# Hybrid layer: chunked recurrence, convolution, spatial gating, gated output projection

A Trainium2 kernel in Tile, and a series of changes to it. Each change is traced through the code, then its result is given.

The kernel normalises the input, projects it with F32R weight pairs in two halves of 1024 tokens, and parks the prepared recurrence, convolution and gating operands in DRAM tiles. Generators merged by a heap in `run` set the priorities of that first phase. In the second phase PE keeps the written order: `chain` steps through 32 chunks of 64 tokens, and each `fill` between its stages runs the forced generators of that frame mixed with filler from `fq`, first `tail` and later one `outgemm` per 128 tokens. PSUM has two slots each for tags "z", "m" and "c", and the SBUF tags drawn through `new` have the counts in `BUFS`. Tracked dependencies and slot releases order the engines, so a tile that waits for a slot can stall PE at its first write.

## The inputs

The reference program's inputs, by name, type and shape:

~~~text
x: float32 [1, 2048, 1024]
p: float32 [1, 1, 2048, 256]
pre_norm_g: float32 [1, 1024]
w_in: float32 [1, 1024, 3712]
sgu_ln_g: float32 [1, 256]
sgu_ln_b: float32 [1, 256]
sgu_w: float32 [1, 4, 128, 128]
sgu_b: float32 [1, 4, 128]
conv_w: float32 [1, 31, 256]
conv_b: float32 [1, 256]
conv_ln_g: float32 [1, 256]
conv_ln_b: float32 [1, 256]
pw_w: float32 [1, 256, 256]
pw_b: float32 [1, 256]
shift_mu: float32 [1, 1664]
w0: float32 [1, 512]
w_up: float32 [1, 64, 512]
a0: float32 [1, 512]
a_up: float32 [1, 64, 512]
k_k: float32 [1, 512]
k_a: float32 [1, 512]
r_k: float32 [1, 8, 64]
lnx_g: float32 [1, 512]
lnx_b: float32 [1, 512]
w_out: float32 [1, 1024, 1024]
post_norm_g: float32 [1, 1024]
ple_w: float32 [1, 256, 1024]
ple_gate_w: float32 [1, 1024, 1024]
ple_gate_b: float32 [1, 1024]
~~~

## The kernel

This version passes the check below. Parts that the changes do not touch are left out, as marked.

~~~python
import heapq
import math
from collections import defaultdict, deque
from contextlib import ExitStack
import concourse.bass as bass
import concourse.tile as tile
from concourse import mybir
from concourse.masks import make_identity
from concourse._compat import with_exitstack
F32 = mybir.dt.float32
F32R = mybir.dt.float32r
AF = mybir.ActivationFunctionType
ALU = mybir.AluOpType
AX = mybir.AxisListType
T = 2048
D = 1024
HT = 1024
DECAY = math.exp(-0.5)
RMS_EPS = 1e-6
LN_EPS = 1e-5
GN_EPS = 64e-5
V_PRE, V_MU, V_W0, V_A0, V_KK, V_KA, V_RK, V_LG, V_LB = 0, 8, 21, 25, 29, 33, 37, 41, 45
V_CB, V_CG, V_CBB, V_PB, V_SG, V_CW = 49, 51, 53, 55, 57, 59
V_N = 59 + 62
BUFS = {"L": 11, "mk": 7, "inv": 6, "w": 6, "jk": 1, "pg": 1, "ri": 1, "yc": 2, "yn": 1, "h": 2}
@with_exitstack
def hybrid_kernel(ctx, tc, x, x_t, w_in, vecs, wup, pw_w, sgu_wt, sgu_lnb, sgu_b,
                  w_out, post_g, p_t, ple_w, gate_w, gate_b, out):
    nc = tc.nc
    sb = ctx.enter_context(tc.tile_pool(name="sb", bufs=1))
    psp = ctx.enter_context(tc.tile_pool(name="ps", bufs=1, space=bass.MemoryType.PSUM))
    dr = ctx.enter_context(tc.tile_pool(name="dr", bufs=1, space=bass.MemoryType.DRAM))
    ab_s = dr.tile([4, 128, T], F32, name="ab_s")
    ar_s = dr.tile([32, 128, 4, 128], F32, name="ar_s")
    bk_s = dr.tile([32, 128, 4, 2, 64], F32, name="bk_s")
    v_s = dr.tile([T, 2, 4, 64], F32, name="v_s")
    bo_s = dr.tile([4, 128, T], F32, name="bo_s")
    sg_s = dr.tile([4, 128, T], F32, name="sg_s")
    mx_s = dr.tile([T, D], F32, name="mx_s")
    uid = [0]
    def nm(s):
        uid[0] += 1
        return f"{s}{uid[0]}"
    def new(tag, shape=(128, 1024), dt=F32):
        return sb.tile(list(shape), dt, tag=tag, bufs=BUFS[tag], name=nm(tag))
    def at(v):
        tc.cur_priority = int(v * 1000)
    def run(streams):
        heap = []
        for i, g in enumerate(streams):
            heapq.heappush(heap, (next(g), i, g))
        while heap:
            t, i, g = heapq.heappop(heap)
            at(t)
            try:
                heapq.heappush(heap, (next(g), i, g))
            except StopIteration:
                pass
    def zps():
        return psp.tile([128, 1024], F32, tag="z", bufs=2, name=nm("z"))
    def mps(shape=(128, 512), tag="m"):
        return psp.tile(list(shape), F32, tag=tag, bufs=2, name=nm(tag))
    epsr = sb.tile([128, 3], F32, name="epsr")
# ... lines 64 to 66 left out
    warm = sb.tile([128, 1], F32, name="warm")
    nc.scalar.activation(warm, epsr[:, 0:1], AF.Sqrt)
    ident = sb.tile([128, 128], F32, name="ident")
    make_identity(nc, ident)
    ones64 = sb.tile([128, 128], F32R, name="ones64")
    onesm = sb.tile([128, 128], F32R, name="onesm")
    mask = sb.tile([128, 128], F32, name="mask")
# ... lines 74 to 79 left out
    for lo in (0, 64):
        nc.gpsimd.affine_select(out=mask[lo:lo + 64, 0:64], in_=mask[lo:lo + 64, 0:64],
                                compare_op=ALU.is_gt, fill=0.0, base=0,
                                pattern=[[1, 64]], channel_multiplier=-1)
        nc.gpsimd.affine_select(out=mask[lo:lo + 64, 64:128], in_=mask[lo:lo + 64, 64:128],
                                compare_op=ALU.is_ge, fill=0.0, base=0,
                                pattern=[[1, 64]], channel_multiplier=-1)
    rst = new("inv", (128, 16, 65))
    nc.gpsimd.memset(rst, 1.0)
    nc.gpsimd.memset(rst[:, :, 0:1], 0.0)
    unit = sb.tile([128, 60], F32, name="unit")
# ... lines 91 to 103 left out
    vc = sb.tile([128, V_N], F32, name="vc")
    nc.scalar.copy(vc, vps)
    om = sb.tile([128, 17], F32, name="om")
# ... lines 107 to 110 left out
    def col(i):
        return vc[:, i:i + 1]
# ... lines 113 to 142 left out
    zl = sb.tile([128, 13], F32, name="zl")
    halo = sb.tile([128, 2, 30], F32, name="halo")
    nc.gpsimd.memset(halo, 0.0)
    pc = sb.tile([128, 32, 4], F32, name="pc")
    def rstd(dst, src, scale, eps_col, n):
        nc.scalar.activation(dst, src, AF.Sqrt, scale=scale, bias=epsr[:, eps_col:eps_col + 1])
        nc.vector.reciprocal(dst, dst)
    def norm_h(g):
        xt = []
        if g == 0:
            for i in range(4):
# ... lines 154 to 158 left out
                rs = sb.tile([128, 2], F32, tag="rs1", bufs=2, name=nm("rs"))
# ... lines 160 to 165 left out
        ssq = sb.tile([128, 4], F32, tag="ssq", bufs=2, name=nm("ssq"))
# ... lines 167 to 170 left out
        rs = sb.tile([128, 4], F32, tag="rs", bufs=2, name=nm("rs"))
# ... lines 172 to 186 left out
    def parts(src, eng):
        hl = [new("mk", dt=F32R) for _ in range(2)]
        nc.scalar.copy(hl[0], src)
        eng.tensor_tensor(out=hl[1], in0=src, in1=hl[0], op=ALU.subtract)
        return hl
    def sums(ps, ones, hls, sl):
        n = 0
        for hl in hls:
            for t in hl:
                nc.tensor.matmul(ps, lhsT=ones, rhs=t[:, sl], start=(n == 0), stop=(n == 2 * len(hls) - 1))
                n += 1
    def recip(t):
        for g in range(4):
            nc.vector.reciprocal(t[:, g * 256:(g + 1) * 256], t[:, g * 256:(g + 1) * 256])
    def build_h(xr, t):
        h = new("h", (128, 2, 8, 512), F32R)
        if len(xr) == 4:
            for i, xi in enumerate(xr):
                sl = slice(i * 128, (i + 1) * 128)
                for b in range(2):
                    at(t + 0.1 * i + 0.05 * b)
                    k4 = slice(4 * b, 4 * b + 4)
                    xb = xi.rearrange("p (k t) -> p k t", t=128)[:, k4]
                    tp = mps((128, 4, 128))
                    for k in range(4):
                        nc.tensor.transpose(tp[:, k, :], xb[:, k], ident)
                    nc.vector.tensor_tensor(out=xb, in0=tp, in1=vc[:, V_PRE + 4 * b:V_PRE + 4 * b + 4].unsqueeze(2)
                                            .to_broadcast([128, 4, 128]), op=ALU.mult)
                    nc.scalar.copy(h[:, 0, k4, sl], xb)
                    nc.vector.tensor_tensor(out=h[:, 1, k4, sl], in0=xb, in1=h[:, 0, k4, sl], op=ALU.subtract)
            return h
        xt, rb, eng = xr
        for k in range(8):
            at(t + 0.05 * k)
            eng.tensor_tensor(out=xt[k], in0=xt[k], in1=rb, op=ALU.mult)
            nc.scalar.activation(h[:, 0, k, :], xt[k], AF.Identity, scale=col(V_PRE + k))
            nc.vector.scalar_tensor_tensor(out=h[:, 1, k, :], in0=xt[k], scalar=col(V_PRE + k),
                                           in1=h[:, 0, k, :], op0=ALU.mult, op1=ALU.subtract)
        return h
    def load_w(*cts, tag="w"):
        wrs = [new(tag) for _ in cts]
        for wr, ct in zip(wrs, cts):
            nc.sync.dma_start(out=wr, in_=w_in[ct])
        r = []
        for wr in wrs:
            ws = [new("w", dt=F32R) for _ in range(2)]
            nc.scalar.copy(ws[0], wr)
            nc.gpsimd.tensor_tensor(out=ws[1], in0=wr, in1=ws[0], op=ALU.subtract)
            r.append(ws)
        return r if len(cts) > 1 else r[0]
    def gemm1(z, ws, h, g):
        n = 0
        for k in range(8):
            for a, b in ((0, 0), (0, 1), (1, 0)):
                nc.tensor.matmul(z[:, g * 512:(g + 1) * 512], lhsT=ws[a][:, k * 128:(k + 1) * 128],
                                 rhs=h[:, b, k, :], start=(n == 0), stop=(n == 23))
                n += 1
                yield 0.216
    def gemm(z, ws, h, g):
        for _ in gemm1(z, ws, h, g):
            pass
    def gemm_t(z, ws, h, first):
        def product(i, a, b, k, start, stop):
            nc.tensor.matmul(z[:, i * 256:(i + 1) * 256], lhsT=h[:, b, k, i * 128:(i + 1) * 128],
                             rhs=ws[k // 4][a][:, (k % 4) * 256:(k % 4 + 1) * 256], start=start, stop=stop)
        if first:
            for i in range(4):
                for n, (a, b) in enumerate(((0, 0), (0, 1), (1, 0))):
                    for k in range(8):
                        product(i, a, b, k, n == 0 and k == 0, n == 2 and k == 7)
            return
        for j in range(2):
            for k in range(8):
                for n, (i, a, b) in enumerate((i, a, b) for a, b in ((0, 0), (0, 1), (1, 0)) for i in (j, j + 2)):
                    product(i, a, b, k, k == 0 and n < 2, k == 7 and n > 3)
    def shift(j, half, z, tag="L"):
        o = new(tag)
        nc.scalar.activation(o, z, AF.Identity, scale=om[:, j:j + 1])
        nc.vector.scalar_tensor_tensor(out=o[:, 1:], in0=z[:, :HT - 1], scalar=col(V_MU + j), in1=o[:, 1:],
                                       op0=ALU.mult, op1=ALU.add)
        if half == 1:
            nc.vector.scalar_tensor_tensor(out=o[:, 0:1], in0=zl[:, j:j + 1], scalar=col(V_MU + j),
                                           in1=o[:, 0:1], op0=ALU.mult, op1=ALU.add)
        else:
            nc.scalar.copy(zl[:, j:j + 1], z[:, HT - 1:HT])
        return o
    def ch(t):
        return t.rearrange("p (c s) -> p c s", s=64)
    ORDER = [2, 8, 3, 6, 24, 9, 7, 12, 16, 13, 20, 17, 21, 4, 14, 0, 18, 22, 15, 19, 5, 23, 1, 10, 11, 25, 26, 27, 28]
    NG = len(ORDER)
    NT = 6
    LORD = [2, 3] + [ct for ct in ORDER if ct not in (2, 3)]
    TG = {ct: i for i, ct in enumerate(ORDER)}
    W, Z, H, X = {}, {}, {}, {}
    XO = ((-1, -0.94, -0.92, -0.88, -0.86), (-0.84, -0.83, -0.82, -0.81, -0.8))
    def s_weights():
        for half in range(2):
            for n, ct in enumerate(LORD):
                if half == 0 and n < 3:
                    yield -0.95
                    if n == 0:
                        W[0, 2], W[0, 3] = load_w(2, 3, tag="inv")
                    elif n == 2:
                        yield -0.93
                        W[0, ct] = load_w(ct, tag="inv")
                elif half == 0 or n < NG - NT + 2:
                    yield half * NG + n - 2.5
                    W[half, ct] = load_w(ct, tag="inv" if n == 2 else "w")
    def s_x():
        for half in range(2):
            b0 = half * (NG - 3.5)
            for g in range(2):
                ng = norm_h(2 * half + g)
                for t in XO[g]:
                    yield b0 + t
                    next(ng, None)
    def s_gemm():
        for half in range(2):
            b0 = half * NG
            yield b0 - 0.79
            H[2 * half] = build_h(X[2 * half], b0 - 1)
            H[2 * half + 1] = build_h(X[2 * half + 1], b0 - 0.4)
            n = 0
            while n < (NG if half == 0 else NG - NT):
                two = half == 0 and n == NG - 2
                yield b0 + n
                cts = ORDER[n:n + 2] if two else ORDER[n:n + 1]
                for ct in cts:
                    Z[half, ct] = zps()
                if cts[0] in (2, 3):
                    gemm_t(Z[half, cts[0]], [W[half, 2], W[half, 3]], H[2 * half + cts[0] - 2],
                           half == 0 and cts[0] == 2)
                    n += 1
                    continue
                for g in range(2):
                    at(b0 + n + (g if two else 0))
                    for ct in cts:
                        gemm(Z[half, ct], W[half, ct], H[2 * half + g], g)
                n += len(cts)
    def s_lora(half, st):
        b0 = half * NG
        yield b0 + TG[24] + 0.1
        zz = Z[half, 24]
        at(b0 + TG[24] - 5)
        o = shift(12, half, zz, "mk")
        nc.scalar.activation(o[0:64, :], o[0:64, :], AF.Tanh)
        st["wa"] = []
        for j, tag in enumerate(("pg", "mk")):
            wa = new(tag, dt=F32R)
            hi, lo = slice(64 * j, 64 * j + 64), slice(64 - 64 * j, 128 - 64 * j)
            nc.scalar.copy(wa[hi], o[hi])
            nc.gpsimd.tensor_tensor(out=wa[lo], in0=o[hi], in1=wa[hi], op=ALU.subtract)
            st["wa"].append(wa)
# ... lines 340 to 368 left out
        def lora(ps, j):
            sl, hi = slice(g * 512, (g + 1) * 512), slice(64 * j, 64 * j + 64)
            nc.tensor.matmul(ps, lhsT=wup_h[:, j, p * 128:(p + 1) * 128], rhs=wa[j][:, sl], start=True, stop=False)
            nc.tensor.matmul(ps, lhsT=wup_l[hi, p * 128:(p + 1) * 128], rhs=wa[j][hi, sl], start=False, stop=True)
# ... lines 373 to 450 left out
    def silu_c(half, p):
        sg = new("pg")
        nc.scalar.activation(sg, Z[half, 25 + p], AF.Silu)
        nc.sync.dma_start(out=sg_s[p, :, half * HT:half * HT + HT], in_=sg)
    def s_silu(half):
        for p in range(4):
            b = half * NG + TG[25 + p]
            yield b + 0.1
            at(b - 5)
            silu_c(half, p)
    def s_sgu(half, st):
# ... lines 462 to 464 left out
        mv = sb.tile([128, 8, 2], F32, tag="mv", bufs=2, name=nm("mv"))
        for g in range(2):
# ... lines 467 to 469 left out
            rs2 = sb.tile([128, 4], F32, tag="rs2", bufs=2, name=nm("rs2"))
            for i in range(4):
                bst = sb.tile([128, 6], F32, tag="st", bufs=4, name=nm("st"))
# ... lines 473 to 502 left out
    def s_pw(half, st):
        b0 = half * NG
        t0 = half * HT
        yield b0 + NG - 8.5
        cv = [st["cv", ct] for ct in range(2)]
        hls = [parts(c, nc.vector) for c in cv]
        for g in range(2):
            sl = slice(g * 512, (g + 1) * 512)
            mp = mps()
            sums(mp, onesm, hls, sl)
            for ct in range(2):
                nc.vector.tensor_tensor(out=cv[ct][:, sl], in0=cv[ct][:, sl], in1=mp, op=ALU.subtract)
        yield b0 + NG - 7.6
        hls = []
        for ct in range(2):
            sq = new("mk")
            nc.scalar.activation(sq, cv[ct], AF.Square)
            hls.append(parts(sq, nc.vector))
        rb = new("mk")
        for g in range(2):
            sl = slice(g * 512, (g + 1) * 512)
            vp = mps()
            sums(vp, onesm, hls, sl)
            nc.scalar.activation(rb[:, sl], vp, AF.Sqrt, bias=epsr[:, 1:2])
        yield b0 + NG - 7.0
        recip(rb)
        for ct in range(2):
# ... lines 530 to 536 left out
                for _ in pw_out(half, ct, st):
                    pass
    def pw_in(half, ct, st):
        st["gb", ct] = gb = new("pg")
        nc.scalar.activation(gb, Z[half, 10 + ct], AF.Silu)
    def pw_out(half, ct, st):
        gb = st["gb", ct]
        for g in range(2):
            sl = slice(g * 512, (g + 1) * 512)
            pp = mps(tag="c")
            for k in range(2):
                nc.tensor.matmul(pp, lhsT=pw_t[:, k, ct * 128:(ct + 1) * 128], rhs=st["cv", k][:, sl],
                                 start=(k == 0), stop=(k == 1))
                yield 0.86
            nc.vector.scalar_tensor_tensor(out=gb[:, sl], in0=pp, scalar=col(V_PB + ct), in1=gb[:, sl],
                                           op0=ALU.add, op1=ALU.mult)
        nc.sync.dma_start(out=ab_s[2 + ct, :, half * HT:half * HT + HT], in_=gb)
    S = []
    S += [s_weights(), s_x(), s_gemm(), s_silu(0), s_const()]
    for half in range(2):
        st = {}
        S += [s_lora(half, st), s_conv(half, 0, st), s_conv(half, 1, st)]
        S += [s_prep(half, p, st) for p in range(4)]
        S += [s_sgu(half, st), s_pw(half, st)]
    def split(dst_hi, dst_lo, src):
        nc.scalar.copy(dst_hi, src)
        nc.vector.tensor_tensor(out=dst_lo, in0=src, in1=dst_hi, op=ALU.subtract)
    run(S)
    P2 = 2 * NG - NT
    wo = []
    def load_wo(k):
        if k % 4 == 0:
            wo.append(new("h", (128, 2, 4, 1024), F32R))
        wr = new("w")
        nc.sync.dma_start(out=wr, in_=w_out[k * 128:(k + 1) * 128, :])
        nc.scalar.copy(wo[-1][:, 0, k % 4, :], wr)
        nc.vector.tensor_tensor(out=wo[-1][:, 1, k % 4, :], in0=wr, in1=wo[-1][:, 0, k % 4, :], op=ALU.subtract)
    def tail():
        cts = ORDER[NG - NT:]
        for n, ct in enumerate(cts[:-2]):
            z = Z[1, ct] = zps()
            for g in range(2):
                yield from gemm1(z, W[1, ct], H[2 + g], g)
            if ct < 12:
                pw_in(1, ct - 10, st)
                yield from pw_out(1, ct - 10, st)
            else:
                silu_c(1, ct - 25)
            if n + 2 < NT:
                W[1, cts[n + 2]] = load_w(cts[n + 2])
        for ct in cts[-2:]:
            Z[1, ct] = zps()
        for g in range(2):
            for ct in cts[-2:]:
                yield from gemm1(Z[1, ct], W[1, ct], H[2 + g], g)
                if g == 1:
                    silu_c(1, ct - 25)
            for k in range(4):
                load_wo(4 * g + k)
        pg.append(new("pg"))
        nc.sync.dma_start(out=pg[0], in_=post_g.partition_broadcast(128))
    fq = deque()
    now = [0]
    forced = defaultdict(list)
    def mix(gens, budget=0.0):
        f = now[0]
        used = owed = 0.0
        for g in gens:
            for c in g:
                used += c
                owed += MIX * c
                if owed > 0.4:
                    for c in pad(owed):
                        used += c
                        owed -= c
        for _ in pad(budget - used):
            pass
    def fill(budget):
        at(P2 + 0.4 * now[0])
        mix(forced.pop(now[0], []), budget)
        now[0] += 1
    def pad(t):
        f = now[0]
        while fq and t > 0 and fq[0][0] <= f:
            try:
                c = next(fq[0][1])
                t -= c
                yield c
            except StopIteration:
                fq.popleft()
    def wait(t):
        yield from pad(t)
    def hot():
        at(P2 + 0.4 * now[0] - 8)
    def load_chunk(u, s, i):
        if i == 0:
            u.update({"ar": [], "bt": [], "bk": [], "mk": []})
        c = 2 * s + i
        arbt = new("L", (128, 2, 4, 128))
# ... lines 636 to 639 left out
        nc.sync.dma_start(out=bk, in_=bk_s[c].rearrange("p q k s -> p q (k s)"))
        u["ar"].append(arbt[:, 0])
        u["bt"].append(arbt[:, 1])
        u["bk"].append(bk)
    def load_v(u, s):
        c = 2 * s
        uv2 = new("L", (128, 2, 2, 256))
        for par in range(2):
            lo = 64 * par
            if c == 0:
                nc.gpsimd.memset(uv2[lo:lo + 64, 0, par, :], 0.0)
            lo = 64 - lo
            for k in range(2):
                nc.sync.dma_start(out=uv2[lo:lo + 64, k, par, :],
                                  in_=v_s[(c + k) * 64:(c + k + 1) * 64, par].rearrange("t q d -> t (q d)"))
        u["uv"] = [uv2[:, 0], uv2[:, 1]]
    def scores(u, i, tag="m"):
        if i == 0:
            u["e"] = new("inv", (128, 4, 8, 32))
        gd = u["e"][:, 0]
        ar, bk, bt = u["ar"][i], u["bk"][i], u["bt"][i]
        mk = new("mk", (128, 2, 4, 128))
        u["mk"].append(mk)
        sp = [mps((128, 4, 128), t) for t in ("m", tag)]
        for par in range(2):
            lo = 64 * par
            for p in range(4):
                nc.tensor.matmul(sp[par][:, p, :], lhsT=bk[lo:lo + 64, p, :], rhs=ar[lo:lo + 64, p, :],
                                 start=True, stop=True)
                yield 0.27
        for par in range(2):
            nc.vector.tensor_tensor(out=mk[:, par], in0=sp[par],
                                    in1=mask.unsqueeze(1).to_broadcast([128, 4, 128]), op=ALU.mult)
        for q in range(4):
            par, s0 = q // 2, 32 * (q % 2)
            nc.scalar.copy(gd[32 * q:32 * q + 32, 4 * i:4 * i + 4, :], mk[32 * q:32 * q + 32, par, :, s0:s0 + 32])
        tp = mps((128, 4, 128))
        for p in range(4):
            nc.tensor.transpose(tp[:, p, :], bk[:, p, :], ident)
            yield 0.22
        nc.scalar.copy(bt, tp)
    def inverse(u, s):
        gd, tmp, td, tn = [u["e"][:, i] for i in range(4)]
        ml = new("inv", (128, 32, 32))
        nc.vector.transpose(out=ml.rearrange("l t s -> l (t s)"),
                            in_=gd.rearrange("p c t -> p t c").unsqueeze(2).to_broadcast([128, 32, 4, 8]))
        tl = gd
        nc.vector.tensor_copy(out=tl, in_=tinit)
        if s % 2 == 0:
            tts[0] = new("inv", (128, 2, 8, 64))
        u["tt"] = tt = tts[0][:, s % 2]
        for q in (1, 3):
            nc.gpsimd.memset(tt[32 * q:32 * q + 32, :, 0:32], 0.0)
        for i in range(2):
            for par in range(2):
                lo = 64 * par
                mk, ar = u["mk"][i], u["ar"][i]
                nc.gpsimd.tensor_copy(out=tt[lo:lo + 32, 4 * i:4 * i + 4, 32:64], in_=mk[lo:lo + 32, par, :, 32:64])
                nc.gpsimd.tensor_copy(out=mk[lo:lo + 64, par, :, 0:64], in_=ar[lo:lo + 64, :, 0:64])
        for m in range(31, 0, -1):
            j0 = m // 4
            nj = 8 - j0
            nc.vector.tensor_tensor(out=tmp[:, :nj, :m], in0=tl[:, j0:, m:m + 1].to_broadcast([128, nj, m]),
                                    in1=ml[:, m, :m].unsqueeze(1).to_broadcast([128, nj, m]), op=ALU.mult)
            nc.vector.tensor_tensor(out=tl[:, j0:, :m], in0=tl[:, j0:, :m], in1=tmp[:, :nj, :m], op=ALU.add)
        nc.vector.transpose(out=td.rearrange("p c (j d) -> p j d c", d=4), in_=tl.rearrange("l j s -> l (j s)"))
        nc.vector.transpose(out=tn.rearrange("p c t -> p (c t)"), in_=td.rearrange("p c t -> p (c t)"))
        for q in range(4):
            s0 = 32 * (q % 2)
            nc.scalar.copy(tt[32 * q:32 * q + 32, :, s0:s0 + 32], td[32 * q:32 * q + 32])
    def below1(u):
        tn = u["e"][:, 3]
        zp = mps((128, 8, 32))
        for cp in range(8):
            for par in range(2):
                lo = 64 * par
                nc.tensor.matmul(zp[lo + 32:lo + 64, cp, :], lhsT=u["tt"][lo:lo + 32, cp, 32:64],
                                 rhs=tn[lo:lo + 32, cp, :], start=True, stop=True, tile_position=(lo, lo + 32))
        zs = u["e"][:, 1]
        for par in range(2):
            lo = 64 * par + 32
            nc.scalar.copy(zs[lo:lo + 32], zp[lo:lo + 32])
        yield 0.6
    def below2(u):
        zs, td, tt = u["e"][:, 1], u["e"][:, 2], u["tt"]
        tp = mps((128, 8, 32))
        for cp in range(8):
            for par in range(2):
                lo = 64 * par
                nc.tensor.matmul(tp[lo:lo + 32, cp, :], lhsT=zs[lo + 32:lo + 64, cp, :],
                                 rhs=td[lo + 32:lo + 64, cp, :], start=True, stop=True, tile_position=(lo + 32, lo))
        for par in range(2):
            lo = 64 * par
            nc.scalar.copy(tt[lo:lo + 32, :, 32:64], tp[lo:lo + 32])
        yield 0.6
    def chain(s, u, i, state, yc):
        c = 2 * s + i
        ar, uv, mk, bt = u["ar"][i], u["uv"][i], u["mk"][i], u["bt"][i]
        hot()
        ru = mps((128, 2, 256), tag="c")
        rp, up = ru[:, 0], ru[:, 1]
        for p in range(4):
            for par in range(2):
                lo = 64 * par
                o = rp[lo:lo + 64, p * 64:(p + 1) * 64]
                nc.tensor.matmul(o, lhsT=mk[:, par, p, 0:64], rhs=uv[:, par, p * 64:(p + 1) * 64],
                                 start=True, stop=True)
        rc = ring[:, c % 2]
        nc.vector.tensor_copy(out=rc, in_=rp)
        fill(BUD + 0.0)
        hot()
        tt = u["tt"]
        for p in range(4):
            for par in range(2):
                lo = 64 * par
                nc.tensor.matmul(up[lo:lo + 64, p * 64:(p + 1) * 64], lhsT=tt[lo:lo + 64, 4 * i + p, :],
                                 rhs=rc[lo:lo + 64, p * 64:(p + 1) * 64], start=True, stop=True)
        nc.scalar.copy(uv[0:64, 0, :], up[0:64, :])
        nc.scalar.copy(uv[64:128, 1, :], up[64:128, :])
        fill(BUD + 0.125)
        hot()
        sy = mps((128, 2, 4, 64), tag="c")
        sp, yp = sy[:, 0], sy[:, 1]
        st2 = ring[:, 2 + (c + 1) % 2]
        if c < 31:
            for p in range(4):
                for par in range(2):
                    lo = 64 * par
                    nc.tensor.matmul(sp[lo:lo + 64, p, :], lhsT=bt[:, p, lo:lo + 64],
                                     rhs=uv[:, par, p * 64:(p + 1) * 64], start=True, stop=True)
            sv = st2.rearrange("p (q d) -> p q d", d=64)
            decay = pc[:, c, :].unsqueeze(2).to_broadcast([128, 4, 64])
            nc.vector.tensor_tensor(out=sv, in0=sp, in1=state.rearrange("p (q d) -> p q d", d=64), op=ALU.add)
            nuv = u["uv"][1] if i == 0 else U[s + 1]["uv"][0]
            for par in range(2):
                hi = slice(64 * par, 64 * par + 64)
                nc.vector.tensor_tensor(out=nuv[hi, par, :].rearrange("p (q d) -> p q d", d=64), in0=sv[hi],
                                        in1=decay[hi], op=ALU.mult)
            nc.gpsimd.tensor_tensor(out=sv, in0=sv, in1=decay, op=ALU.mult)
        fill(BUD + -1.0)
        hot()
        for p in range(4):
            for par in range(2):
                lo = 64 * par
                o = yp[lo:lo + 64, p, :]
                nc.tensor.matmul(o, lhsT=state[lo:lo + 64, p * 64:(p + 1) * 64], rhs=ar[lo:lo + 64, p, 64:128],
                                 start=True, stop=False)
                nc.tensor.matmul(o, lhsT=uv[:, par, p * 64:(p + 1) * 64], rhs=mk[:, par, p, 64:128],
                                 start=False, stop=True)
        nc.scalar.copy(yc[:, :, 64 * i:64 * i + 64], yp)
        return st2
    F = {}
    def norm1(t, yc):
        yn = new("yn", (128, 512))
        yk = mps(tag="c")
        for p in range(4):
            nc.tensor.transpose(yk[:, p * 128:(p + 1) * 128], yc[:, p, :], ident)
        yield 0.43
        yv = yk.rearrange("t (h d) -> t h d", d=64)
        gmv = sb.tile([128, 8, 2], F32, tag="mv", bufs=2, name=nm("gmv"))
        for h in range(8):
            st = sb.tile([128, 6], F32, tag="st", bufs=4, name=nm("st"))
            nc.vector.bn_stats(out=st, in_=yv[:, h, :])
            nc.vector.bn_aggr(out=gmv[:, h, :], in_=st)
        grs = sb.tile([128, 8], F32, tag="grs", bufs=2, name=nm("grs"))
        rstd(grs, gmv[:, :, 1], 1.0, 2, 8)
        yh = yn.rearrange("t (h d) -> t h d", d=64)
        nc.vector.tensor_tensor(out=yh, in0=yv, in1=gmv[:, :, 0:1].to_broadcast([128, 8, 64]), op=ALU.subtract)
        nc.gpsimd.tensor_tensor(out=yh, in0=yh, in1=grs.unsqueeze(2).to_broadcast([128, 8, 64]), op=ALU.mult)
        tsl = slice(t * 128, (t + 1) * 128)
        bs = new("w", (128, 2, 4, 128))
        nc.sync.dma_start(out=bs[:, 0], in_=bo_s[:, :, tsl].rearrange("q p t -> p q t"))
        nc.sync.dma_start(out=bs[:, 1], in_=sg_s[:, :, tsl].rearrange("q p t -> p q t"))
        oc = new("w", (128, 8, 128))
        nc.sync.dma_start(out=oc[:, 0:4, :], in_=ab_s[:, :, tsl].rearrange("q p t -> p q t"))
        F[t] = (yn, bs, oc)
    def norm2(t):
        yn, bs, oc = F[t]
        yt = mps((128, 4, 128))
        for p in range(4):
            nc.tensor.transpose(yt[:, p, :], yn[:, p * 128:(p + 1) * 128], ident)
        yield 0.43
        for p in range(4):
# ... lines 823 to 826 left out
        oT = [new("w", (128, 8, 128), F32R) for _ in range(2)]
        nc.scalar.copy(oT[0], oc)
        nc.gpsimd.tensor_tensor(out=oT[1], in0=oc, in1=oT[0], op=ALU.subtract)
        F[t] = oT
    def outgemm(t):
# ... lines 832 to 834 left out
        for k in range(8):
            for nh in range(2):
                for n, (a, b) in enumerate(((0, 0), (0, 1), (1, 0))):
                    nc.tensor.matmul(mx[:, nh * 512:(nh + 1) * 512], lhsT=oT[a][:, k, :],
                                     rhs=wo[k // 4][:, b, k % 4, nh * 512:(nh + 1) * 512],
                                     start=(k == 0 and n == 0), stop=(k == 7 and n == 2))
                    yield 0.216
        jk = new("jk")
        sq = sb.tile([128, 1], F32, tag="sq1", bufs=2, name=nm("sq"))
# ... lines 844 to 865 left out
    G = {}
# ... lines 867 to 879 left out
    def gate_tr(i):
        x2, pT, xT = G[i]
        for b in range(2):
            tp = mps((128, 4, 128))
            for k in range(4):
                nc.tensor.transpose(tp[:, k, :], x2[:, (4 * b + k) * 128:(4 * b + k + 1) * 128], ident)
            nc.scalar.copy(xT[0][:, 4 * b:4 * b + 4, :], tp)
            nc.vector.tensor_tensor(out=xT[1][:, 4 * b:4 * b + 4, :], in0=tp,
                                    in1=xT[0][:, 4 * b:4 * b + 4, :], op=ALU.subtract)
    def gate_mm(i):
# ... lines 890 to 892 left out
        gz = zps()
        ot = new("inv")
        blocks = (range(4), range(4, 8)) if i == 0 else (range(8),)
        pps = []
        def pp_mm(nh):
            pp = mps(tag="c")
            pps.append(pp)
            n = 0
            for k in range(2):
                for a, b in ((0, 0), (0, 1), (1, 0)):
                    nc.tensor.matmul(pp, lhsT=pT[:, a, k, :], rhs=gw[8 + k][b][:, nh * 512:(nh + 1) * 512],
                                     start=(n == 0), stop=(n == 5))
                    n += 1
                    yield 0.216
        def tail_out(sl, z, pp):
            nc.vector.tensor_tensor(out=ot[:, sl], in0=z, in1=gbb[:, sl], op=ALU.add)
            nc.scalar.activation(ot[:, sl], ot[:, sl], AF.Sigmoid)
            nc.vector.tensor_tensor(out=ot[:, sl], in0=pp, in1=ot[:, sl], op=ALU.mult)
            nc.vector.tensor_tensor(out=ot[:, sl], in0=ot[:, sl], in1=x2[:, sl], op=ALU.add)
        for ks in blocks:
            last = ks[-1] == 7
            for nh in range(2):
                if ks[0] == 0:
                    yield from pp_mm(nh)
                w = 256 if i == 15 and nh == 1 else 512
                for c0 in range(512 * nh, 512 * nh + 512, w):
                    sl = slice(c0, c0 + w)
                    z = mps()[:, 0:w] if c0 == 768 else gz[:, sl]
                    for k in ks:
                        for n, (a, b) in enumerate(((0, 0), (0, 1), (1, 0))):
                            nc.tensor.matmul(z, lhsT=xT[a][:, k, :], rhs=gw[k][b][:, sl],
                                             start=(k == 0 and n == 0), stop=(k == 7 and n == 2))
                            yield 0.216
                    if last:
                        tail_out(sl, z, pps[nh][:, c0 % 512:c0 % 512 + w])
                        if i == 15:
                            nc.sync.dma_start(out=out[tsl, sl], in_=ot[:, sl])
            if not last:
                yield None
        if i < 15:
            nc.sync.dma_start(out=out[tsl, :], in_=ot)
    NS = 16
    BUD = 2.1
    MIX = 0.7
    U = [{} for _ in range(NS + 1)]
    tts = [None]
    def call(fn, *a):
        def g():
            fn(*a)
            return
            yield
        return g()
    pg = []
    with tc.manual_schedule(engines={mybir.EngineType.PE}):
        at(P2)
        ring = new("ri", (128, 4, 256))
        state = ring[:, 2]
        nc.gpsimd.memset(state, 0.0)
        for s in range(3):
            for i in range(2):
                load_chunk(U[s], s, i)
            if s == 0:
                load_v(U[0], 0)
        tl = tail()
        fq.append((0, tl))
        def go(t, *gens):
            at(P2)
            mix(gens, t)
        go(9.75)
        for s in range(2):
            for i in range(2):
                go(0.85, scores(U[s], i, "c"))
            inverse(U[s], s)
        go(23.0)
        go(1.7, below1(U[0]))
        go(1.1, below2(U[0]))
        for s in range(NS):
            f = now[0]
            at(P2 + 0.4 * f)
            if s + 1 < NS:
                un = U[s + 1]
# ... lines 974 to 977 left out
            if s + 2 < NS:
                un = U[s + 2]
                forced[f + 1].append(scores(un, 0))
                forced[f + 2].append(scores(un, 1))
                forced[f + 2].append(call(inverse, un, s + 2))
            if s + 3 < NS:
# ... lines 984 to 986 left out
            if s == NS - 2:
# ... lines 988 to 990 left out
                forced[f + 12].append(call(gate_tr, 0))
            yc = new("yc", (128, 4, 128))
            for i in range(2):
                state = chain(s, U[s], i, state, yc)
            f = now[0]
            forced[f + 0].append(norm1(s, yc))
            forced[f + 2].append(norm2(s))
            fq.append((f + (3 if s >= NS - 3 else 5), outgemm(s)))
            U[s].clear()
        P3 = P2 + 0.4 * now[0]
        gates = [gate_mm(0)]
        def upto(g):
            for c in g:
                if c is None:
                    return
        fill(BUD)
        while fq and fq[0][0] <= now[0] + 3:
            fill(BUD)
        now[0] += 1
        fill(0)
# ... lines 1011 to 1024 left out
_TC = dict(schedule_with_timeline_sim=True)
_NAMES = ["x", "x_t", "w_in", "vecs", "wup", "pw_w", "sgu_wt", "sgu_lnb", "sgu_b",
# ... lines 1027 to 1029 left out
    def c(a):
        return np.ascontiguousarray(a)
    def rows(a):
        return np.reshape(a, (-1, 128))
# ... lines 1034 to 1055 left out
def kernel(**inputs):
# ... lines 1057 to 1062 left out
    for name in _NAMES:
        a = laid[name]
        arrays[f"in_{name}_dram"] = a
        args.append(nc.dram_tensor(f"in_{name}_dram", a.shape, mybir.dt.from_np(a.dtype), kind="ExternalInput").ap())
    args.append(nc.dram_tensor("out_0_dram", (T, D), F32, kind="ExternalOutput").ap())
# ... lines 1068 to 1072 left out
~~~

## The check

Each version is built for the chip and then run in the instruction-level simulator with its race detector on. The run must end, and the outputs must be finite and agree with the reference within bounds. A version can fail by a data race (a PSUM bank conflict among them), a semaphore race, a deadlock, NaN or inf, wrong values, a read of memory that it has not written, or a refusal by the build. The simulator fills memory that was never written with NaN and refuses most reads of bytes that still belong to an earlier tile. Tile gives a tile its slot at its first write; tiles of one tag take their slots in the order in which the code first writes them, while other ready work may be reordered; a deadlock over slots is found when the kernel is built.

## Change 1, to the kernel above

~~~diff
--- before.py
+++ after.py
@@ -37,6 +37,7 @@
     bo_s = dr.tile([4, 128, T], F32, name="bo_s")
     sg_s = dr.tile([4, 128, T], F32, name="sg_s")
     mx_s = dr.tile([T, D], F32, name="mx_s")
+    w_s = dr.tile([29, 128, 2, 1024], F32, name="w_s")
     uid = [0]
     def nm(s):
         uid[0] += 1
@@ -232,8 +233,15 @@
             ws = [new("w", dt=F32R) for _ in range(2)]
             nc.scalar.copy(ws[0], wr)
             nc.gpsimd.tensor_tensor(out=ws[1], in0=wr, in1=ws[0], op=ALU.subtract)
+            for j in range(2):
+                nc.sync.dma_start(out=w_s[ct, :, j], in_=ws[j].bitcast(F32))
             r.append(ws)
         return r if len(cts) > 1 else r[0]
+    def again(ct):
+        ws = [new("w", dt=F32R) for _ in range(2)]
+        for j in range(2):
+            nc.sync.dma_start(out=ws[j].bitcast(F32), in_=w_s[ct, :, j])
+        return ws
     def gemm1(z, ws, h, g):
         n = 0
         for k in range(8):
@@ -289,9 +297,12 @@
                     elif n == 2:
                         yield -0.93
                         W[0, ct] = load_w(ct, tag="inv")
-                elif half == 0 or n < NG - NT + 2:
-                    yield half * NG + n - 2.5
-                    W[half, ct] = load_w(ct, tag="inv" if n == 2 else "w")
+                elif half == 0:
+                    yield n - 2.5
+                    W[0, ct] = load_w(ct, tag="inv" if n == 2 else "w")
+                elif n < NG - NT + 2:
+                    yield NG + n - 2.5
+                    W[1, ct] = again(ct)
     def s_x():
         for half in range(2):
             b0 = half * (NG - 3.5)
@@ -583,7 +594,7 @@
             else:
                 silu_c(1, ct - 25)
             if n + 2 < NT:
-                W[1, cts[n + 2]] = load_w(cts[n + 2])
+                W[1, cts[n + 2]] = again(cts[n + 2])
         for ct in cts[-2:]:
             Z[1, ct] = zps()
         for g in range(2):
~~~

The split weight tiles of the first half are stored to a DRAM tile `w_s`, and the second half reloads them with `again` in place of `load_w`. Two things are to be checked: whether the F32R matmuls may read `ws` tiles filled by a DMA through `bitcast(F32)`, and whether every `w_s[ct, :, j]` that `again` reads has been written and is ordered before the read.

`ws` is declared `dt=F32R`, and both new `dma_start` calls view it through `bitcast(F32)`, so each copy on the sync queue is F32 to F32. The DMA page of the Trainium skill says that a float32r destination always casts and that casts belong to the GpSimd queue; through the view nothing is cast. The bytes that come back are those that the copy and the subtraction made, and the matmuls may read them once the DMA has landed, a tracked dependency.

The stores stand in the second loop of `load_w`, `for wr in wrs:`, which does not bind `ct`. There `ct` is what `for wr, ct in zip(wrs, cts):` left, the last of `cts`. With one argument that is right. `load_w(2, 3, tag="inv")` leaves 3, so both pairs go to `w_s[3]`, block 3's pair last.

No other call of half 0 loads block 2: n = 1 loads nothing, and n = 2 onwards takes 8, 6, 24 and the rest. In half 1, n = 0 calls `again(2)`. Its first DMA reads `w_s[2, :, 0]`, which nothing has written, so every element is NaN.

Verdict: it produces NaN or inf.

Result: the version produced NaN or inf.

~~~text
NonfiniteError: w_s_70 has 131072 nan elements, 100%
~~~

## Change 2, to the kernel above

~~~diff
--- before.py
+++ after.py
@@ -547,7 +547,7 @@
             for k in range(2):
                 nc.tensor.matmul(pp, lhsT=pw_t[:, k, ct * 128:(ct + 1) * 128], rhs=st["cv", k][:, sl],
                                  start=(k == 0), stop=(k == 1))
-                yield 0.86
+            yield 1.72
             nc.vector.scalar_tensor_tensor(out=gb[:, sl], in0=pp, scalar=col(V_PB + ct), in1=gb[:, sl],
                                            op0=ALU.add, op1=ALU.mult)
         nc.sync.dma_start(out=ab_s[2 + ct, :, half * HT:half * HT + HT], in_=gb)
@@ -599,17 +599,15 @@
     now = [0]
     forced = defaultdict(list)
     def mix(gens, budget=0.0):
-        f = now[0]
-        used = owed = 0.0
+        done = owed = 0.0
         for g in gens:
             for c in g:
-                used += c
                 owed += MIX * c
                 if owed > 0.4:
                     for c in pad(owed):
-                        used += c
+                        done += c
                         owed -= c
-        for _ in pad(budget - used):
+        for _ in pad(budget - done):
             pass
     def fill(budget):
         at(P2 + 0.4 * now[0])
@@ -736,30 +734,35 @@
         c = 2 * s + i
         ar, uv, mk, bt = u["ar"][i], u["uv"][i], u["mk"][i], u["bt"][i]
         hot()
-        ru = mps((128, 2, 256), tag="c")
-        rp, up = ru[:, 0], ru[:, 1]
+        rs = mps((128, 2, 4, 64), tag="c")
+        rp, sp = rs[:, 0], rs[:, 1]
         for p in range(4):
             for par in range(2):
                 lo = 64 * par
-                o = rp[lo:lo + 64, p * 64:(p + 1) * 64]
-                nc.tensor.matmul(o, lhsT=mk[:, par, p, 0:64], rhs=uv[:, par, p * 64:(p + 1) * 64],
+                nc.tensor.matmul(rp[lo:lo + 64, p, :], lhsT=mk[:, par, p, 0:64], rhs=uv[:, par, p * 64:(p + 1) * 64],
                                  start=True, stop=True)
         rc = ring[:, c % 2]
-        nc.vector.tensor_copy(out=rc, in_=rp)
-        fill(BUD + 0.0)
+        nc.vector.tensor_copy(out=rc, in_=rp.rearrange("p q d -> p (q d)"))
+        fill(BUD)
         hot()
+        uy = mps((128, 2, 4, 64), tag="c")
+        up, yp = uy[:, 0], uy[:, 1]
         tt = u["tt"]
         for p in range(4):
             for par in range(2):
                 lo = 64 * par
-                nc.tensor.matmul(up[lo:lo + 64, p * 64:(p + 1) * 64], lhsT=tt[lo:lo + 64, 4 * i + p, :],
+                nc.tensor.matmul(up[lo:lo + 64, p, :], lhsT=tt[lo:lo + 64, 4 * i + p, :],
                                  rhs=rc[lo:lo + 64, p * 64:(p + 1) * 64], start=True, stop=True)
-        nc.scalar.copy(uv[0:64, 0, :], up[0:64, :])
-        nc.scalar.copy(uv[64:128, 1, :], up[64:128, :])
-        fill(BUD + 0.125)
+        for p in range(4):
+            for par in range(2):
+                lo = 64 * par
+                nc.tensor.matmul(yp[lo:lo + 64, p, :], lhsT=state[lo:lo + 64, p * 64:(p + 1) * 64],
+                                 rhs=ar[lo:lo + 64, p, 64:128], start=(p == 0), stop=False,
+                                 skip_group_check=True)
+        nc.scalar.copy(uv[0:64, 0, :], up[0:64].rearrange("p q d -> p (q d)"))
+        nc.scalar.copy(uv[64:128, 1, :], up[64:128].rearrange("p q d -> p (q d)"))
+        fill(BUD)
         hot()
-        sy = mps((128, 2, 4, 64), tag="c")
-        sp, yp = sy[:, 0], sy[:, 1]
         st2 = ring[:, 2 + (c + 1) % 2]
         if c < 31:
             for p in range(4):
@@ -767,6 +770,12 @@
                     lo = 64 * par
                     nc.tensor.matmul(sp[lo:lo + 64, p, :], lhsT=bt[:, p, lo:lo + 64],
                                      rhs=uv[:, par, p * 64:(p + 1) * 64], start=True, stop=True)
+        for p in range(4):
+            for par in range(2):
+                lo = 64 * par
+                nc.tensor.matmul(yp[lo:lo + 64, p, :], lhsT=uv[:, par, p * 64:(p + 1) * 64],
+                                 rhs=mk[:, par, p, 64:128], start=False, stop=True, skip_group_check=True)
+        if c < 31:
             sv = st2.rearrange("p (q d) -> p q d", d=64)
             decay = pc[:, c, :].unsqueeze(2).to_broadcast([128, 4, 64])
             nc.vector.tensor_tensor(out=sv, in0=sp, in1=state.rearrange("p (q d) -> p q d", d=64), op=ALU.add)
@@ -776,22 +785,13 @@
                 nc.vector.tensor_tensor(out=nuv[hi, par, :].rearrange("p (q d) -> p q d", d=64), in0=sv[hi],
                                         in1=decay[hi], op=ALU.mult)
             nc.gpsimd.tensor_tensor(out=sv, in0=sv, in1=decay, op=ALU.mult)
-        fill(BUD + -1.0)
-        hot()
-        for p in range(4):
-            for par in range(2):
-                lo = 64 * par
-                o = yp[lo:lo + 64, p, :]
-                nc.tensor.matmul(o, lhsT=state[lo:lo + 64, p * 64:(p + 1) * 64], rhs=ar[lo:lo + 64, p, 64:128],
-                                 start=True, stop=False)
-                nc.tensor.matmul(o, lhsT=uv[:, par, p * 64:(p + 1) * 64], rhs=mk[:, par, p, 64:128],
-                                 start=False, stop=True)
         nc.scalar.copy(yc[:, :, 64 * i:64 * i + 64], yp)
+        fill(BUD)
         return st2
     F = {}
     def norm1(t, yc):
         yn = new("yn", (128, 512))
-        yk = mps(tag="c")
+        yk = mps()
         for p in range(4):
             nc.tensor.transpose(yk[:, p * 128:(p + 1) * 128], yc[:, p, :], ident)
         yield 0.43
@@ -932,7 +932,7 @@
         if i < 15:
             nc.sync.dma_start(out=out[tsl, :], in_=ot)
     NS = 16
-    BUD = 2.1
+    BUD = 1.9
     MIX = 0.7
     U = [{} for _ in range(NS + 1)]
     tts = [None]
@@ -961,7 +961,7 @@
         go(9.75)
         for s in range(2):
             for i in range(2):
-                go(0.85, scores(U[s], i, "c"))
+                go(2.1, scores(U[s], i, "c"))
             inverse(U[s], s)
         go(23.0)
         go(1.7, below1(U[0]))
~~~

`chain` regroups its PSUM tiles into `rs` and `uy`, splits the `yp` accumulation around a fill, moves `yk` to tag "m" and changes the pacing. Two things are to be checked: whether no "c" tile is first written in a fill while `rs` and `uy` hold both slots, and whether `start=(p == 0)` makes each `yp` column sum exactly its two products in the bank shared with `up`.

Tag "c" has two slots. During the second fill `rs` still awaits `sp` and `uy` its second products, both later on PE, so both slots stay taken. The forced `scores(un, 0)`, `scores(un, 1)`, `norm1`, `norm2`, `below1` and `below2` all draw from tag "m". `pp` comes from `tail`, whose two `pw_out` calls end after 2 × (48 × 0.216 + 2 × 1.72) = 27.6 of filler. `mix` draws at least its budget, and `go(9.75)`, four calls of 2.1 and `go(23.0)` draw 41.15 before the first `chain`. `gate_mm` runs after the loop. No "c" tile is first written there.

`uy` is one 2 KiB bank. The `p == 0` matmuls cover partitions 0–63 and 64–127. By the PSUM page of the Trainium skill, a start clears the bits of the whole bank in those quadrants and leaves the data, so `up` stays readable. For p = 1 to 3 the state product finds clear bits and overwrites; each second product finds set bits and adds. `sp` lies in `rs`, another bank, and the second loop also runs at c = 31. Each column sums exactly its two products.

Verdict: it passes the check.

Result: the version passed the check.

## Change 3, on top of change 2

~~~diff
--- before.py
+++ after.py
@@ -543,7 +543,7 @@
         gb = st["gb", ct]
         for g in range(2):
             sl = slice(g * 512, (g + 1) * 512)
-            pp = mps(tag="c")
+            pp = mps(tag="c" if half == 0 else "m")
             for k in range(2):
                 nc.tensor.matmul(pp, lhsT=pw_t[:, k, ct * 128:(ct + 1) * 128], rhs=st["cv", k][:, sl],
                                  start=(k == 0), stop=(k == 1))
@@ -659,12 +659,12 @@
         mk = new("mk", (128, 2, 4, 128))
         u["mk"].append(mk)
         sp = [mps((128, 4, 128), t) for t in ("m", tag)]
-        for par in range(2):
-            lo = 64 * par
-            for p in range(4):
+        for p in range(4):
+            for par in range(2):
+                lo = 64 * par
                 nc.tensor.matmul(sp[par][:, p, :], lhsT=bk[lo:lo + 64, p, :], rhs=ar[lo:lo + 64, p, :],
                                  start=True, stop=True)
-                yield 0.27
+        yield 1.35
         for par in range(2):
             nc.vector.tensor_tensor(out=mk[:, par], in0=sp[par],
                                     in1=mask.unsqueeze(1).to_broadcast([128, 4, 128]), op=ALU.mult)
@@ -674,7 +674,7 @@
         tp = mps((128, 4, 128))
         for p in range(4):
             nc.tensor.transpose(tp[:, p, :], bk[:, p, :], ident)
-            yield 0.22
+        yield 0.45
         nc.scalar.copy(bt, tp)
     def inverse(u, s):
         gd, tmp, td, tn = [u["e"][:, i] for i in range(4)]
@@ -791,7 +791,7 @@
     F = {}
     def norm1(t, yc):
         yn = new("yn", (128, 512))
-        yk = mps()
+        yk = mps(tag="c")
         for p in range(4):
             nc.tensor.transpose(yk[:, p * 128:(p + 1) * 128], yc[:, p, :], ident)
         yield 0.43
~~~

The second half's `pp` moves to tag "m", `yk` returns to tag "c", and `scores` yields once after each group of PE instructions. Two things are to be checked: whether `yk` can take and free a "c" slot between the first writes of `rs` and `uy`, and whether `pp` shares the two "m" slots with `sp` and `tp` without a wait on later PE work.

`norm1(s, yc)` is forced in the first fill of the next `chain`, after the `rp` matmuls and before `uy`. `rs` holds one "c" slot. The previous `rs` and `uy` are read by VectorE and ScalarE after matmuls that are earlier on PE, so the other slot comes free. `mix` exhausts each forced generator, so the four transposes, `bn_stats` and the subtraction into `yh` are all issued within this fill, and `yn` was last read by `norm2` four frames earlier. VectorE alone frees `yk`, and `uy` then has its slot. Forced `scores` use tag "m".

The second half's `pp` is written only in `tail`, through by 27.6 of filler; the setup draws at least 41.15 before the first `chain`. `pp` therefore meets only the setup `scores`, where `sp[0]` and `tp` are "m" and `sp[1]` is "c". Each generator now yields when all matmuls of its tiles are issued: `yield 1.35` after eight, `yield 0.45` after four transposes, `yield 1.72` after both k. A suspended "m" tile waits only for the mask product, the copy to `bt` or the `scalar_tensor_tensor` into `gb`, none of which needs later PE work.

Verdict: it passes the check.

Result: the version passed the check.

## Change 4, to the kernel above

~~~diff
--- before.py
+++ after.py
@@ -767,6 +767,12 @@
                     lo = 64 * par
                     nc.tensor.matmul(sp[lo:lo + 64, p, :], lhsT=bt[:, p, lo:lo + 64],
                                      rhs=uv[:, par, p * 64:(p + 1) * 64], start=True, stop=True)
+        for p in range(4):
+            for par in range(2):
+                lo = 64 * par
+                nc.tensor.matmul(yp[lo:lo + 64, p, :], lhsT=uv[:, par, p * 64:(p + 1) * 64],
+                                 rhs=mk[:, par, p, 64:128], start=False, stop=True, skip_group_check=True)
+        if c < 31:
             sv = st2.rearrange("p (q d) -> p q d", d=64)
             decay = pc[:, c, :].unsqueeze(2).to_broadcast([128, 4, 64])
             nc.vector.tensor_tensor(out=sv, in0=sp, in1=state.rearrange("p (q d) -> p q d", d=64), op=ALU.add)
~~~

A second set of `uv` by `mk` matmuls into `yp` is issued with `start=False` before the existing `yp` loop. Two things are to be checked: whether at `c == 31`, where no `sp` matmul precedes them, these matmuls accumulate only onto PSUM that `sy` itself has written, and whether the later `start=True` matmuls leave each product counted once in the `yp` copied to `yc`.

`sy` is one 2 KiB bank, with `sp` in columns 0–255 and `yp` in 256–511. While c < 31 the `sp` matmuls come first with `start=True`; by the PSUM page of the Trainium skill each clears the bits of the whole bank in its quadrants, so the inserted matmuls overwrite. At c == 31 the `sp` loop is skipped, and the inserted loop, outside that `if`, is the first write of `sy`, with `start=False`. Nothing has cleared the bank for it.

The slot's earlier "c" tile was a `ru`, a `sy` or a `yk`. The last PE writes of each, at p = 3, reach columns 448–511 and leave their bits set, and reads by ScalarE or VectorE clear none. `yp[:, 3, :]` is exactly those columns, so its inserted matmul adds to bytes that still belong to the earlier tile. The simulator refuses that read.

The later loop opens each `o` with `start=True`, which overwrites it, and adds the `mk` product once, so the inserted product is discarded. A chip would drop the stale sum the same way and take no harm; only the simulator's rule is broken.

Verdict: it reads memory that it has not written, or goes out of bounds.

Result: the version read memory that it had not written, or went out of bounds.

~~~text
RuntimeError: Attempt to read data for psum tensor c1285_11564 (id: 412) accessed memory that's potentially conflicting with
  - c1271_11446 (line 62, id: 408)
~~~

## Change 5, on top of change 3

~~~diff
--- before.py
+++ after.py
@@ -791,7 +791,7 @@
     F = {}
     def norm1(t, yc):
         yn = new("yn", (128, 512))
-        yk = mps(tag="c")
+        yk = mps()
         for p in range(4):
             nc.tensor.transpose(yk[:, p * 128:(p + 1) * 128], yc[:, p, :], ident)
         yield 0.43
@@ -932,7 +932,7 @@
         if i < 15:
             nc.sync.dma_start(out=out[tsl, :], in_=ot)
     NS = 16
-    BUD = 1.9
+    BUD = 2.1
     MIX = 0.7
     U = [{} for _ in range(NS + 1)]
     tts = [None]
@@ -961,7 +961,7 @@
         go(9.75)
         for s in range(2):
             for i in range(2):
-                go(2.1, scores(U[s], i, "c"))
+                go(0.85, scores(U[s], i, "c"))
             inverse(U[s], s)
         go(23.0)
         go(1.7, below1(U[0]))
~~~

`yk` moves to tag "m", `BUD` rises to 2.1, and each setup `scores` call gets a budget of 0.85. Two things are to be checked: whether `fq` runs `tail` and `outgemm` early enough that "w" slots are free for later `bs`, `oc` and `oT` tiles, and whether `yk` can take and free an "m" slot among `sp`, `tp` and the other forced tiles.

`done` in `mix` counts only filler, so while `fq` has due work every fill draws at least 2.1, ten steps of 0.216, whatever is forced. `tail` has 288 such steps and four of 1.72. The setup draws the four long steps and 46 + 2 + 10 + 91 + 8 + 6 = 163 short ones, the 2 and the 10 through `MIX`. The other 125 end in fill 11. By then blocks 27 and 28 have returned four of the six "w" slots, ahead of `norm2(1)` in fill 14; an `oT[1]` of `norm2(0)` that waits until then is read by no PE instruction before `outgemm(0)`. The `wr` tiles of `load_wo` take "w" slots too, but PE reads none of them, and each is freed by its copy and subtraction into `wo`, whose "h" slots `H[2]` and `H[3]` leave after matmuls earlier in `tail`. `outgemm(t)` may start by fill 6t + 11, and its 48 matmul steps are through by fill 6t + 17. `norm2(t + 2)` comes in fill 6t + 20, with two older `oT`, `bs`, `oc` and two new `oT`: six.

`yk` is written in the first fill of the next `chain`; `scores` follow one and two fills later. `mix` runs each forced generator to its end, so earlier "m" tiles have all their matmuls issued. `bn_stats` and the subtraction into `yh` free `yk`, with `yn` read four frames before. No wait reaches later PE work.

Verdict: it passes the check.

Result: the version passed the check.
